# A change to a kernel

A Trainium2 kernel in raw Bass. Each change is traced through the code before it is run; then its result is given, and at the end why.

## The inputs

From the reference program:

~~~python
D_MODEL = 1024
BATCH = 1
SEQ = 512
DEPTH = 2
N_A_LAYERS = DEPTH // 2
N_B_LAYERS = DEPTH - N_A_LAYERS
D_SSM = D_MODEL
SSM_GROUP = 16
N_GROUPS = D_SSM // SSM_GROUP
STATE = 64
N_HEADS = 16
HEAD_DIM = 64
D_ATT = N_HEADS * HEAD_DIM
D_FF = 2816
CONV_W = 3
Q_BLOCK = 128
EPS = 1e-6
DT_MIN = 1e-3
DT_MAX = 1e-1
CTX_LEN = 256
GRID_W = 64
ROPE_BASE = 10000.0
GQA_HEADS = 8
GQA_KV_HEADS = 2
GQA_HEAD_DIM = 64
MLA_HEADS = 8
MLA_Q_RANK = 256
MLA_KV_RANK = 128
MLA_NOPE_DIM = 64
MLA_ROPE_DIM = 32
MLA_V_DIM = 64
ATTN_WIDTH = GQA_HEADS * GQA_HEAD_DIM + MLA_HEADS * MLA_V_DIM
ATTN_SPLITS = (GQA_HEADS * GQA_HEAD_DIM, GQA_KV_HEADS * GQA_HEAD_DIM, GQA_KV_HEADS * GQA_HEAD_DIM,
               MLA_Q_RANK, MLA_KV_RANK, MLA_ROPE_DIM, ATTN_WIDTH)
ATTN_IN = (GQA_HEADS + 2 * GQA_KV_HEADS) * GQA_HEAD_DIM + MLA_Q_RANK + MLA_KV_RANK + MLA_ROPE_DIM + ATTN_WIDTH
HY_WIDTH = D_MODEL
HY_ORDER = 2
HY_SHORT = 3
HY_BANDS = 16
HY_EMB = 1 + 2 * HY_BANDS
HY_FFN = 64
def setup_inputs(seed=0):
    out = dict(first_inputs(seed))
    for name, value in second_inputs(seed + 1).items():
        if name != "x":
            out[name + "_2"] = value
    return out
def setup_inputs(seed=0):
    import zlib
    import numpy as np
    out = dict(_drawn_inputs(seed))
    spreads = {}
    factors = {'norm_mix': 5.403,
     'norm_ffn': 2.794,
     'norm_kv': 5.363,
     'norm_final': 2.871,
     'ssm_a_re': 8.0,
     'ssm_b_re': 3.208,
     'ssm_b_im': 3.172,
     'ssm_c_re': 3.218,
     'ssm_c_im': 3.164,
     'ffn_conv_b': 8.0,
     'ctx_2': 3.129,
     'ada_b_2': 4.483,
     'norm_w_2': 4.952,
     'attn_q_norm_2': 8.0,
     'attn_k_norm_2': 8.0,
     'mla_q_norm_2': 8.0,
     'mla_kv_norm_2': 8.0,
     'hy_conv_b_2': 21.495,
     'hy_ffn_b1_2': 4.393,
     'hy_ffn_b2_2': 3.472,
     'hy_freq_2': 8.0}
    for name, (base, spread) in spreads.items():
        noise = np.random.default_rng([zlib.crc32(name.encode()), seed]).standard_normal(out[name].shape)
        drawn = base * np.exp(spread * noise) if base else spread * noise
        out[name] = __import__('jax').numpy.asarray(drawn.astype(out[name].dtype))
    for name, factor in factors.items():
        out[name] = (out[name] * factor).astype(out[name].dtype)
    return out
~~~

## The kernel

This version passes the check below. Parts that the changes do not touch are left out, as marked.

~~~python
from contextlib import ExitStack
import numpy as np
import concourse.bass as bass
from concourse import mybir
ALU = mybir.AluOpType
ACT = mybir.ActivationFunctionType
AX = mybir.AxisListType
F32 = mybir.dt.float32
F32R = mybir.dt.float32r
P = 128
D = 1024
KT = D // P
L = 512
LC = 256
LA = LC + L
F = 2816
FT = F // P
G, GS, ST = 64, 16, 64
GH = G // 2
CH = 8
NC_ = L // CH
# ... lines 22 to 24 left out
PANEL = 8 * 256
SLOTS = 4
HALF = KT * P
# ... lines 28 to 45 left out
MATS = {n: i for i, n in enumerate(("ident", "ones", "negtri", "negones", "blk", "rope", "later"))}
def build(nc, A, out):
    ctx = ExitStack()
    with ctx:
# ... lines 50 to 62 left out
        with nc.sbuf_tensor("Hb", [P, KT * L], F32) as Hb, nc.sbuf_tensor("ring", [P, SLOTS * PANEL], F32) as ring, \
                nc.sbuf_tensor("big", [P, BIG], F32) as big:
            pass
        with nc.sbuf_tensor("h_hi", [P, KT * L], F32R) as h_hi, nc.sbuf_tensor("raw", [P, 4 * HALF], F32) as raw, \
                nc.sbuf_tensor("h_lo", [P, KT * L], F32R) as h_lo, nc.sbuf_tensor("f_hi", [P, FT * L], F32R) as f_hi, \
                nc.sbuf_tensor("f_lo", [P, FT * L], F32R) as f_lo, nc.sbuf_tensor("w_hi", [P, 2 * HALF], F32R) as w_hi, \
                nc.sbuf_tensor("w_lo", [P, 2 * HALF], F32R) as w_lo, \
                nc.sbuf_tensor("ffn_buf", [P, BIG - 2 * FT * L - 4 * HALF], F32) as ffn_buf:
            pass
        with nc.sbuf_tensor("fore", [P, KT * L + SLOTS * PANEL + 26624], F32), \
                nc.sbuf_tensor("tail", [P, BIG - 26624], F32R) as tail:
            pass
        ctx.enter_context(nc.sbuf_tensor("rest", [P, KT * L + SLOTS * PANEL + BIG], F32))
# ... lines 76 to 78 left out
        def mat(n):
            return mats[:, MATS[n] * P:(MATS[n] + 1) * P]
        def col(n, i=0, r=P):
            return cols[0:r, COLS[n] + i:COLS[n] + i + 1]
        bank_full = [sem(f"bank_full{b}") for b in range(8)]
        bank_free = [sem(f"bank_free{b}") for b in range(8)]
        slot_full = [sem(f"slot_full{s}") for s in range(SLOTS)]
        raw_full = [sem(f"raw_full{s}") for s in range(4)]
        S = {n: sem(n) for n in (
# ... lines 88 to 94 stand in the diff
            "q_split", "k_split", "q_both0", "q_both1", "q_both2", "q_both3", "k_both",
            "w3_in", "conv_done", "lo_done", "k_rest", "q_low",
            "v_read",
            "neg_ready", "lat_hi", "lat_lo", "g_hi", "g_lo", "z_hi", "z_lo", "sp_hi", "sp_lo", "k_zeroed", "k_alone0", "k_alone1",
            "cols_in", "bc_in",
            "diag", "o2_part",
            "rope_in", "roped", "q_pe_in", "km_ready", "neg_max", "hid_in", "hid_ready", "dec_in", "absr", "abs_used", "abs_sum",
            "evod", "spec_out", "spec_in", "spec_read", "spec_used", "yw", "cs_ready",
            "zs_ready", "z_ready", "gate2", "out_done", "ctx_in", "dft_in", "result_out", "kpe_ready", "qkv_ready",
# ... lines 104 to 121 left out
        def ps(key, n=1):
            b = tile[key][0]
            return psum[:, b:b + n, :] if n > 1 else psum[:, b, :]
# ... lines 125 to 134 left out
        def panel(pe, src, kts, width=256):
            s = ring_turn[0] % slots_used[0]
            ring_turn[0] += 1
            loads.append([src, ring[:, s * PANEL:s * PANEL + kts * width], slot_full[s], occupant[s]])
            loaded[s] += 16
            pe.wait_ge(slot_full[s], loaded[s])
            return s, ring[:, s * PANEL:s * PANEL + kts * width].rearrange("p (k n) -> p k n", k=kts)
# ... lines 142 to 155 left out
        def half_panel(pe, src, kts):
# ... lines 157 to 159 left out
            loads.append([src, raw[:, (n % 4) * HALF:(n % 4) * HALF + kts * P], raw_full[n % 4], after])
# ... lines 161 to 180 left out
        SPLIT_AT = {n: KT * i for i, n in enumerate(("ffn0", "kv", "mix1", "ffn1", "nw1"))}
# ... lines 182 to 184 left out
        GATED_AT = (32, 34, 36, 38, 48, 56, 64)
        def sm_head(n):
            return 2 * (n // 8) + n % 2, (n // 2) % 4
        def values_read(n):
            p_ = n // 2
            return full(("o2", p_ // 2)) if p_ % 2 else (S["o2_part"], p_ // 2 + 1)
        block = ctx.enter_context(nc.Block())
        def bigv(at, w):
# ... lines 193 to 201 stand in the diff
        U = Hb[:, :].rearrange("p (g c) -> p g c", g=G)
        XST = bigv(XS, 65 * 64).rearrange("p (c r g) -> p c r g", c=65, r=2)
        CAR = bigv(CAO, 4608).rearrange("p (g j h) -> p g j h", g=GH, j=9)
        CAI = bigv(CAO + 4608, 4608).rearrange("p (g j h) -> p g j h", g=GH, j=9)
        BB = sq[:, 0:1024].rearrange("p (r g h) -> p r g h", r=2, g=GH)
        PW = sq[:, 1024:1600].rearrange("p (r j g) -> p r j g", r=2, j=9)
        RTMP = sq[:, 1600:1728].rearrange("p (a r g) -> p a r g", a=2, r=2)
        A8 = sq[:, 1728:1856].rearrange("p (a r g) -> p a r g", a=2, r=2)
        CC = scr[:, 0:1024].rearrange("p (r g h) -> p r g h", r=2, g=GH)
        CT = scr[:, 1024:2048].rearrange("p (r g h) -> p r g h", r=2, g=GH)
        BRAW = bigv(P2, 1024).rearrange("p (r g h) -> p r g h", r=2, g=GH)
        PTMP = bigv(P2 + 1024, 256).rearrange("p (r a g) -> p r a g", r=2, a=4)
        BB_PS = psum[:, 4:6, :].rearrange("p r (g h) -> p r g h", g=GH)
        BTMP = psum[:, 6:8, :].rearrange("p r (g h) -> p r g h", g=GH)
# ... lines 216 to 221 left out
        H_PARTS = {"ffn0": (LATE_HI, LATE_LO), "kv": (LATE_HI, LATE_LO), "mix1": (HHI, HLO), "ffn1": (HHI, HLO),
# ... lines 223 to 247 left out
        def ada_sums(j):
# ... lines 249 to 256 left out
        def half(h):
            return slice(64 * (h % 2), 64 * (h % 2) + 64)
# ... lines 259 to 266 left out
        SP_PARTS = ((512, ZW), (0, 512))
        K_ALONE = [[f_lo[:, 2304 + i * P:2304 + (i + 1) * P] for i in range(4)],
                   [v[:, at + i * P:at + (i + 1) * P] for v, at in ((f_lo, 2816), (h_lo, 3840)) for i in range(2)]]
        WT = [Hb[:, 0:ZW], Hb[:, ZW:2 * ZW], Hb[:, 2 * ZW:3 * ZW], ring[:, 2 * PANEL:2 * PANEL + ZW]]
# ... lines 271 to 277 left out
        QS = h_lo[:, :].rearrange("p (h t) -> p h t", h=8)
        Q_REST = h_hi[:, 2048:4096].rearrange("p (k t) -> p k t", k=4)
        PR = [sq[:, 0:LA], sq[:, LA:2 * LA], bigv(4096 + 4 * LA, LA)]
        QA = Hb[:, 2048:4096].rearrange("p (k t) -> p k t", k=4)
# ... lines 282 to 291 left out
        KPE = Hb[:, 0:LA]
# ... lines 293 to 379 left out
        def _(pe):
# ... lines 381 to 388 left out
            def sum_product(o, w, v, first, last):
                for j in range(4):
                    i = pe.matmul(o[32 * j:32 * j + 32, 0:P], w, v[:, j * P:(j + 1) * P], start=first, stop=last,
                                  skip_group_check=True)
# ... lines 393 to 417 left out
            def norm(name):
                src, n, m, _ = norm_src(name)
# ... lines 420 to 447 left out
            def lin(name, w, nb, src, kts=KT, wait=None, n=L, ms=2, x_base=None, beside=None):
                for p_ in range(nb):
                    s, wp = panel(pe, w[p_][:, :], kts)
                    for m in range(ms):
                        key = (name, ms * p_ + m)
                        o = take(pe, key, release=x_release(x_base, ms * p_ + m))
                        for k in range(kts):
                            if wait and p_ == 0 and m == 0:
                                wait(k)
                            i = pe.matmul(o[:, 0:n], wp[:, k, m * P:(m + 1) * P], src(k), start=k == 0,
# ... lines 458 to 486 left out
            for t in range(8):
                key = ("U", t)
# ... lines 489 to 493 left out
                for g_ in range(8):
                    for jp in range(2):
                        i = pe.matmul(o[jp * 64:jp * 64 + 64, g_ * 64:g_ * 64 + 64],
                                      UTM[:, 8 * t + g_, :, :].rearrange("p j h -> p (j h)"), mat("ident")[:, jp:P:2],
# ... lines 498 to 508 left out
            for t in range(8):
                key = ("V", t)
                o = take(pe, key)
                if t == 0:
                    for q in range(8):
                        pe.wait_ge(*free(("U", q)))
                    for q in range(16):
                        pe.wait_ge(*free(("bt", q)))
                for r in range(2):
                    for g_ in range(4):
                        for gh in range(2):
                            c0 = (r * 4 + g_) * 64
                            i = pe.matmul(o[gh * 64:gh * 64 + 64, c0:c0 + 64],
                                          BT[:, r, 4 * t + g_, gh * 64:gh * 64 + 64],
                                          U[:, gh * GH + 4 * t + g_, :], start=True, stop=True)
                fills(i, key)
            for t in range(8):
                key = ("K", t)
                o = take(pe, key)
                if t == 0:
                    pe.wait_ge(S["ca_ready"], 1)
                    pe.wait_ge(S["bbz_ready"], 3)
                for g_ in range(4):
                    for r, ca in enumerate((CAR, CAI)):
# ... lines 533 to 548 stand in the diff
                    for gh in range(2):
                        h0 = gh * 64
                        for r, ca in enumerate((CAR, CAI)):
                            i = pe.matmul(tiles[t][h0:h0 + 64, g_ * P:(g_ + 1) * P], XST[h0:h0 + 64, 0:64, r, gi],
                                          ca[h0:h0 + 64, gi, 1:9, :].rearrange("p j h -> p (j h)"),
                                          start=False, stop=r == 1, skip_group_check=True)
                fills(i, ("Y", t))
            for m in range(8):
                key = ("YT", m)
# ... lines 558 to 562 left out
                for jo in range(CH):
# ... lines 564 to 566 left out
            def lin_split(key_of, w, tiles, hi_wait, lo_wait, beside=None, x_base=None, h=(HHI, HLO), mid=None):
                h_of, l_of = [(lambda k, v=v: v[k] if isinstance(v, list) else v[:, k, :]) for v in h]
                for t in range(tiles):
                    key = key_of(t)
                    o = take(pe, key, release=x_release(x_base, t))
                    hi, lo = half_panel(pe, w[t][:, :], KT)
                    for k in range(KT):
                        if t == 0:
                            hi_wait(k)
                        pe.matmul(o, hi[:, k, :], h_of(k), start=k == 0, stop=False)
                        pe.matmul(o, lo[:, k, :], h_of(k), start=False, stop=False)
                    if mid:
                        mid(t)
                    for k in range(KT):
                        if t == 0:
                            lo_wait(k)
                        i = pe.matmul(o, hi[:, k, :], l_of(k), start=False, stop=k == KT - 1)
# ... lines 584 to 594 left out
            def ada_turn(j):
                key = ("ada", j)
                o = take(pe, key)
                pe.wait_ge(S["ada_sums"], j + 1)
                for v in range(1 + (j < 24)):
                    i = pe.transpose(o[:, v * P:(v + 1) * P], ada_sums(j)[:, v, :], mat("ident"))
                fills(i, key)
            def ffn(l):
# ... lines 603 to 607 left out
                for m in range(KT):
                    key = (f"down{l}", m)
                    o = take(pe, key, release=x_release(8 + 16 * l, m))
                    for kc in range(3):
                        kn = min(KT, FT - KT * kc)
                        hi, lo = half_panel(pe, A[f"ffn_w_down{l}"][m][:, kc * HALF:kc * HALF + kn * P], kn)
                        for k in range(kn):
# ... lines 615 to 617 left out
                            pe.matmul(o, hi[:, k, :], FHI[:, kk, :], start=kk == 0, stop=False)
                            pe.matmul(o, lo[:, k, :], FHI[:, kk, :], start=False, stop=False)
                            i = pe.matmul(o, hi[:, k, :], flo(l, kk), start=False, stop=kk == FT - 1)
# ... lines 621 to 635 left out
            for c in range(2):
                tiles = [take(pe, ("v", c, t)) for t in range(4)]
                for q in range(4):
                    hi, lo = half_panel(pe, A["kv_v"][4 * c + q][:, :], KT)
                    hi, lo = (w.rearrange("p k n -> p (k n)").rearrange("p (k n) -> p k n", k=2) for w in (hi, lo))
# ... lines 641 to 657 left out
            def scores(h):
                o = z_of(h)
                if h == 0:
                    keep_clock(8, 7)
                    pe.wait_ge(S["masks_ready"], 2)
# ... lines 663 to 669 left out
                for i in (1, 3, 2, 0):
# ... lines 671 to 674 left out
                    pe.matmul(zblk(o, i), KS[:, h, i * P:(i + 1) * P], Q_TWICE[h][:, i * P:L], start=i != 3, stop=False,
                              skip_group_check=True)
                    pe.matmul(zblk(o, i), K_ALONE[h % 2][i], Q_LOW[h // 2][:, i * P:L], start=False, stop=False,
                              skip_group_check=True)
                    m = pe.matmul(zblk(o, i)[:, 0:P], masks[:, 0, :], masks[:, 1, :], start=False, stop=False,
                                  skip_group_check=True)
# ... lines 681 to 683 left out
            def cumulate(h):
# ... lines 685 to 688 left out
                def tri(i, sp):
                    return pe.matmul(zblk(o, i), NEGTRI, sp[:, ZAT[i]:ZAT[i] + L - P * i], start=False, stop=True,
                                     skip_group_check=True)
# ... lines 692 to 709 left out
            def values(t, late):
# ... lines 711 to 720 left out
                for i in (1, 2, 3) if late else (0,):
                    for h in (2 * t, 2 * t + 1):
                        r = 64 * (h % 2)
                        m = pe.matmul(o[r:r + 64, i * P:L], VT[:, i, h * HD:(h + 1) * HD],
                                      WT[h % 4][:, ZAT[i]:ZAT[i] + L - P * i], start=i == 0, stop=i == 3,
                                      skip_group_check=True)
# ... lines 727 to 937 left out
            def z_turn(o_, hf):
                for t in range(4):
                    key = ("zt", o_, hf, t)
                    o = take(pe, key)
                    for c in range(4):
# ... lines 943 to 945 left out
                        p0 = t // 2 + 256 * (t % 2)
                        i = pe.transpose(o[:, c * P:(c + 1) * P], Z0[:, k, p0:p0 + 255:2], mat("ident"))
                    fills(i, key)
            def z_spectrum(o_, hf, f):
                u = 4 * o_ + 2 * hf + f
                for a, (tab, par) in enumerate(((FWDC, 0), (FWDC, 1), (FWDS, 0), (FWDS, 1))):
                    key = ("sp", u, a)
                    o = take(pe, key)
                    for t in range(2):
                        if f == 0 and a in (0, 1):
                            pe.wait_ge(*free(("zt", o_, hf, 2 * par + t)))
# ... lines 957 to 959 left out
            def z_back(o_, hf):
                keys = [("y", o_, 4 * hf + c) for c in range(4)]
                for f in range(2):
                    for c in range(4):
# ... lines 964 to 966 left out
                        if c == 0:
                            pe.wait_ge(S["yw"], 2 * (2 * o_ + hf) + f + 1)
# ... lines 969 to 1000 left out
        def _(sp):
            def put(dst, src, s):
                sp.dma_start(dst, src).then_inc(S[s], 16)
# ... lines 1004 to 1007 left out
            for n, (src, dst, landed, after) in enumerate(loads):
# ... lines 1009 to 1020 left out
                sp.dma_start(dst, src).then_inc(landed, 16)
# ... lines 1022 to 1026 left out
        def _(act):
            steps = [0]
            def step(i):
                i.then_inc(S["act_step"], 1)
                steps[0] += 1
            def own():
                act.wait_ge(S["act_step"], steps[0])
            n_used, n_x = [0], [0]
            def norm(name, ready=None, then=None, mid=None):
                src, n, _, d = norm_src(name)
# ... lines 1037 to 1063 left out
            def evac(key, dst, src=None, func=ACT.Copy, **kw):
                act.wait_ge(*full(key))
                frees(act.activation(dst, ps(key) if src is None else src, func, **kw), key)
# ... lines 1067 to 1117 left out
            act.wait_ge(S["dve_step"], 1)
# ... lines 1119 to 1138 left out
            for t in range(8):
                evac(("U", t), U[:, 8 * t:8 * t + 8, :].rearrange("p g c -> p (g c)"))
            for t in range(16):
                r, g = t // 8, (t % 8) * 4
                evac(("bt", t), BT[:, r, g:g + 4, :].rearrange("p g m -> p (g m)"), scale=1.0 - 2.0 * r)
            for t in range(8):
                key = ("V", t)
                act.wait_ge(*full(key))
                if t == 0:
                    act.wait_ge(*full(("U", 7)))
# ... lines 1149 to 1159 stand in the diff
                frees(act.activation(YTM[:, :, 64 * t:64 * t + 64].rearrange("p j (g h) -> p g j h", g=4),
                                     ps(key).rearrange("p (g j h) -> p g j h", g=4, j=CH), ACT.Gelu_apprx_tanh), key)
            split_hi(0)
            split_hi(1)
            for m in range(8):
                key = ("YT", m)
                act.wait_ge(*full(key))
                act.activation(HHI[:, m, :].rearrange("p (c j) -> p j c", j=CH),
                               ps(key).rearrange("p (j c) -> p j c", j=CH), ACT.Copy).then_inc(S["yt_hi"], 1)
            for m in range(8):
# ... lines 1170 to 1174 left out
                evac(("glu", 2 * m + 1), scr[:, (m % 2) * L:(m % 2 + 1) * L], func=ACT.Sigmoid)
# ... lines 1176 to 1248 left out
            def softplus(h):
# ... lines 1250 to 1259 left out
                for q, (lo, hi) in enumerate(SP_PARTS):
                    if h >= 1:
                        weights(h - 1, q)
                    act.activation(LN_[b][:, lo:hi], LN_[b][:, lo:hi], ACT.Ln, bias=1.0).then_inc(S["ln_ready"], 1)
            def weights(h, q):
# ... lines 1265 to 1267 left out
                lo, hi = SP_PARTS[q]
# ... lines 1269 to 1306 left out
            def small_squares(i):
                name = SMALL_NORMS[i]
                src, n, _, _ = norm_src(name)
# ... lines 1310 to 1368 left out
            def sm_evac(n):
                if n >= 4:
                    act.wait_ge(*values_read(n - 4))
                for c in range(1 + (n % 2 == 0)):
                    evac(("pt", n, c), PT[n % 4][:, 3 * c:3 * c + 3, :],
                         src=ps(("pt", n, c))[:, 0:384].rearrange("p (s n) -> p s n", s=3))
# ... lines 1375 to 1428 left out
            def z_turn(o_, hf):
                if 2 * o_ + hf:
                    act.wait_ge(*full(("sp", 4 * o_ + 2 * hf - 1, 3)))
# ... lines 1432 to 1440 left out
            def z_skip(o_, hf):
                act.wait_ge(*full(("zt", o_, hf, 3)))
                for k in range(4 * hf, 4 * hf + 4):
# ... lines 1444 to 1448 left out
            for n in range(32):
# ... lines 1450 to 1456 left out
                else:
# ... lines 1458 to 1463 left out
                    evac(("zg", t), SILU_G[t % 2], func=ACT.Silu)
# ... lines 1465 to 1480 left out
        def _(pool):
            steps = [0]
            def step(i):
                i.then_inc(S["pool_step"], 1)
                steps[0] += 1
            def own():
                pool.wait_ge(S["pool_step"], steps[0])
            pool.wait_ge(S["bc_in"], 32)
            pool.wait_ge(S["pw_ready"], 1)
            for j in range(9):
                wr, wi = (PW[:, r, j, :].rearrange("p (g a) -> p g a", a=1).broadcast_to([P, GH, GS]) for r in range(2))
# ... lines 1492 to 1495 left out
                step(pool.tensor_tensor(CAR[:, :, j, :], CAR[:, :, j, :], CT[:, 0, :, :], ALU.subtract))
# ... lines 1497 to 1502 left out
            for hf in range(2):
                pool.dma_start(scr[16 * hf:16 * hf + 16, 0:GH], A["ssm_d"][:, hf * GH:(hf + 1) * GH]).then_inc(S["d_in"], 16)
            pool.sem_inc(S["ca_ready"], 1)
            pool.wait_ge(*full(("bt", 15)))
            pool.memset(bigv(P1, 8192), 0.0).then_inc(S["t_zero"], 1)
            pool.wait_ge(S["d_in"], 32)
            eye = scr[0:32, 64:80]
            step(pool.tensor_tensor(eye, mat("ident")[0:32, 0:16], mat("ident")[0:32, 16:32], ALU.add))
            own()
            dg = CT[0:32, 0, :, :]
            pool.tensor_tensor(dg, eye.rearrange("p (a h) -> p a h", a=1).broadcast_to([32, GH, GS]),
                               scr[0:32, 0:GH].rearrange("p (g a) -> p g a", a=1).broadcast_to([32, GH, GS]), ALU.mult) \
                .then_inc(S["k_diag"], 1)
# ... lines 1516 to 1526 stand in the diff
                pool.tensor_tensor(lo, raw[:, (n % 4) * HALF:(n % 4) * HALF + w], hi.bitcast(F32), ALU.subtract) \
                    .then_inc(S["w_lo"], 1)
            def ada_load(j):
                if j >= 2:
                    pool.wait_ge(S["ada_sums"], j - 1)
                if j == ADA_UP:
                    pool.wait_ge(S["lo_done"], FT)
                pool.dma_start(ada_weights(j), A[f"ada_w{j // 24}"][j % 24][:, :].rearrange("p (k n) -> p k n", k=KT)) \
# ... lines 1535 to 1543 left out
            def other_half(sig, h, dst, src):
                pool.dma_start(dst[half(h + 1), :], src[half(h), :]).then_inc(S[sig], 16)
# ... lines 1546 to 1593 left out
            for a in range(2):
                own_, other = slice(64 * a, 64 * a + 64), slice(64 - 64 * a, 128 - 64 * a)
# ... lines 1596 to 1598 left out
            for t in range(4):
                for a in range(2):
                    own_, other = slice(64 * a, 64 * a + 64), slice(64 - 64 * a, 128 - 64 * a)
# ... lines 1602 to 1645 left out
        def _(dve):
            steps = [0]
            def step(i):
                i.then_inc(S["dve_step"], 1)
                steps[0] += 1
            def own():
                dve.wait_ge(S["dve_step"], steps[0])
            TT, TS, STT = dve.tensor_tensor, dve.tensor_scalar, dve.scalar_tensor_tensor
# ... lines 1654 to 1665 left out
            def norm(name, gain, dst, shift=None, sig="h_ready"):
                src, n, _, _ = norm_src(name)
                r = inv_rms(name)
                for k, s in enumerate(src):
                    if shift is None:
                        STT(dst(k), s, gain(k), r, ALU.mult, ALU.mult).then_inc(S[sig], 1)
                    else:
                        step(STT(dst(k), s, gain(k), r, ALU.mult, ALU.mult))
                        if k:
                            dve.wait_ge(S["dve_step"], steps[0] - 1)
                            TS(dst(k - 1), dst(k - 1), shift(k - 1), None, ALU.add).then_inc(S[sig], 1)
                if shift is not None:
                    own()
                    TS(dst(k), dst(k), shift(k), None, ALU.add).then_inc(S[sig], 1)
# ... lines 1680 to 1714 left out
            step(dve.memset(PW[:, 0, 0, :], 1.0))
            step(dve.memset(PW[:, 1, 0, :], 0.0))
            step(TT(PW[:, 0, 1, :], mag, cs, ALU.mult))
            step(TT(PW[:, 1, 1, :], mag, sn, ALU.mult))
            own()
            def bc(v, a):
                return v.rearrange("p (a g) -> p a g", a=1).broadcast_to([P, a, 32])
            t1, t2 = PTMP[:, 0, :, :], PTMP[:, 1, :, :]
            for w in (1, 2, 4):
                lo = slice(1, 1 + w)
                hi = slice(1 + w, 1 + 2 * w)
                step(TT(PW[:, 0, hi, :], PW[:, 0, lo, :], bc(PW[:, 0, w, :], w), ALU.mult))
                step(TT(t1[:, 0:w], PW[:, 1, lo, :], bc(PW[:, 1, w, :], w), ALU.mult))
                step(TT(PW[:, 1, hi, :], PW[:, 0, lo, :], bc(PW[:, 1, w, :], w), ALU.mult))
                step(TT(t2[:, 0:w], PW[:, 1, lo, :], bc(PW[:, 0, w, :], w), ALU.mult))
                own()
                step(TT(PW[:, 0, hi, :], PW[:, 0, hi, :], t1[:, 0:w], ALU.subtract))
                step(TT(PW[:, 1, hi, :], PW[:, 1, hi, :], t2[:, 0:w], ALU.add))
# ... lines 1733 to 1737 left out
            step(TS(am1, PW[:, 0, 1, :], -1.0, None, ALU.add))
# ... lines 1739 to 1743 left out
            step(TT(ta, PW[:, 1, 1, :], aim, ALU.mult))
            step(TT(fi, PW[:, 1, 1, :], are, ALU.mult))
# ... lines 1746 to 1748 left out
            step(TT(fi, fi, tb, ALU.subtract))
# ... lines 1750 to 1753 left out
            def bh(v):
                return v.rearrange("p (g a) -> p g a", a=1).broadcast_to([P, GH, GS])
            def cmul(dst, br, bi, wr, wi, tr, ti):
# ... lines 1757 to 1761 left out
                step(TT(dst[0], dst[0], tr, ALU.subtract))
# ... lines 1763 to 1768 left out
            for q, (s_, r_) in enumerate(((0, 0), (0, 0), (1, 1), (1, 1))):
                step(TS(A8[:, q // 2, q % 2, :], PW[:, s_, 8, :], -1.0 if q == 3 else 1.0, None, ALU.mult))
# ... lines 1771 to 1775 left out
            step(TS(BB[:, 1, :, :], BB[:, 1, :, :], -1.0, None, ALU.mult))
            BAv = BA[:, :, :, :].rearrange("p r g (j h) -> p r g j h", j=CH)
            for j in range(CH):
                cmul((BAv[:, 0, :, j, :], BAv[:, 1, :, j, :]), BB_PS[:, 0, :, :], BB_PS[:, 1, :, :], PW[:, 0, 7 - j, :],
                     PW[:, 1, 7 - j, :], BTMP[:, 0, :, :], BTMP[:, 1, :, :])
                own()
            dve.sem_inc(S["ba_ready"], 1)
            dve.wait_ge(S["consts_in"], 16)
            dve.tensor_copy(masks[:, 0, :], mat("ident")).then_inc(S["masks_ready"], 1)
            dve.tensor_copy(masks[:, 1, :], mat("later")).then_inc(S["masks_ready"], 1)
            dve.wait_ge(*full(("u", 3, 1)))
            dve.memset(ring[:, 2 * PANEL:3 * PANEL], 0.0).then_inc(S["bbz_ready"], 1)
            dve.wait_ge(S["bbz_ready"], 1)
            for hf in range(2):
# ... lines 1790 to 1807 stand in the diff
                o = 48 * l + (8 * part + k) * 2 + c
                return ada[:, o:o + 1]
            for m in range(8):
                key = ("YT", m)
                dve.wait_ge(*full(key))
                dve.wait_ge(S["yt_hi"], m + 1)
                frees(TT(HLO[:, m, :].rearrange("p (c j) -> p j c", j=CH), ps(key).rearrange("p (j c) -> p j c", j=CH),
                         HHI[:, m, :].bitcast(F32).rearrange("p (c j) -> p j c", j=CH), ALU.subtract), key)
            def add_square(name, k):
# ... lines 1817 to 1819 left out
                if name == "nw0":
# ... lines 1821 to 1823 left out
                    else:
                        TS(WEIGHTED, total, SUM_COLS[:, 0, 16:17], None, ALU.mult).then_inc(S["sq_sum"], 1)
# ... lines 1826 to 1833 left out
            def rest(name, k):
                hi, lo = H_PARTS[name]
                dve.wait_ge(S["h_hi"], SPLIT_AT[name] + k + 1)
                STT(lo[:, k, :], X[:, k, :], col(name, k), hi[:, k, :].bitcast(F32), ALU.mult, ALU.subtract) \
# ... lines 1838 to 1877 left out
            def ada_sum(j):
# ... lines 1879 to 1884 left out
                for k in range(KT):
                    for v in range(nv):
# ... lines 1887 to 1893 left out
                        if k == KT - 1 and v == nv - 1:
                            i.then_inc(S["ada_sums"], 1)
# ... lines 1896 to 1931 left out
            def norm_split(name, gain, shift, ks, r):
                at = SPLIT_AT[name]
                def split_h(k):
                    dve.wait_ge(S["h_hi"], at + k + 1)
                    TT(HLO[:, k, :], split_buf(name, k), HHI[:, k, :].bitcast(F32), ALU.subtract).then_inc(S["h_lo"], 1)
                for k in ks:
# ... lines 1938 to 1944 left out
                    TS(v, v, shift(k), None, ALU.add).then_inc(S["h_raw"], 1)
# ... lines 1946 to 1952 left out
            def ffn(l):
# ... lines 1954 to 1960 left out
                def gate_lo(m):
                    dve.wait_ge(S["gate_hi"], FT * l + m + 1)
                    TT(flo(l, m), SILU[:, m % 2, :], FHI[:, m, :].bitcast(F32), ALU.subtract).then_inc(S["lo_done"], 1)
# ... lines 1964 to 1991 left out
                def finish(m):
# ... lines 1993 to 2001 left out
                    if m == 6:
                        dve.wait_ge(*full(("rb", "ctx")))
                        for k in range(KT):
# ... lines 2005 to 2007 left out
                            TS(XC[:, k, :], XC[:, k, :], adac(0, 0, k, 1), None, ALU.add).then_inc(S["ctx_ready"], 1)
# ... lines 2009 to 2058 left out
            for h in range(HEADS + 3):
                if h < HEADS:
                    for q, (lo, hi) in enumerate(SP_PARTS):
# ... lines 2062 to 2068 left out
                        dve.tensor_copy(SPH[:, lo:hi], sp).then_inc(S["sp_hi"], 1)
                        dve.wait_ge(S["sp_hi"], n)
                        TT(SPL[:, lo:hi], sp, SPH[:, lo:hi].bitcast(F32), ALU.subtract).then_inc(S["sp_lo"], 1)
# ... lines 2072 to 2089 left out
            for k in range(KT):
                dve.wait_ge(S["lat_hi"], k + 1)
                TT(LAT_LO[k], HA[:, k, LC:LA], LAT_HI[k].bitcast(F32), ALU.subtract).then_inc(S["lat_lo"], 1)
# ... lines 2093 to 2101 left out
            for t in (4, 0, 1, 2, 3):
# ... lines 2103 to 2112 left out
                for a in range(2):
                    rr = slice(64 * a, 64 * a + 64)
                    v, hi, lo, sig = (QA[rr, t, :], QS[rr, 2 * t + a, :], Q_REST[rr, t, :], "q_split") if t < 4 else \
                        (KA2[rr, :], KH[rr, a, :], KL[rr, a, :], "k_split")
                    dve.tensor_copy(hi, v).then_inc(S[sig], 1)
                    dve.wait_ge(S[sig], 2 * a + 1 + (4 * t if t < 4 else 0))
                    TT(lo, v, hi.bitcast(F32), ALU.subtract).then_inc(S[sig], 1)
            def rope_queries(g):
                turned = scr[:, g * L:(g + 1) * L]
# ... lines 2122 to 2127 left out
                TT(QPE[g], QPE[g], turned, ALU.add).then_inc(S["roped"], 1)
            def rope_key():
                k_, turned = KPE[64:96, LC:LA], scr[64:96, 0:L]
# ... lines 2131 to 2134 left out
                TT(k_, k_, turned, ALU.add).then_inc(S["kpe_ready"], 1)
            def sm_max(n):
# ... lines 2137 to 2142 left out
                TS(small[:, 576 + n % 4:577 + n % 4], mx, -sm_scale(n), None, ALU.mult).then_inc(S["neg_max"], 1)
            def sm_inv(n):
# ... lines 2145 to 2150 left out
                TS(DIAG[:, n % 8, :], mat("ident"), inv, None, ALU.mult).then_inc(S["diag"], 1)
# ... lines 2152 to 2166 left out
            def gated_lo(t):
                dve.wait_ge(S["g_hi"], t + 1)
                dve.wait_ge(*full(("s", 31)))
                TT(HLO[:, t, :], G2[:, t, :], HHI[:, t, :].bitcast(F32), ALU.subtract).then_inc(S["g_lo"], 1)
# ... lines 2171 to 2185 left out
            def hidden_arg(i_):
# ... lines 2187 to 2201 left out
                TS(a, a, PI_SAFE, -PI_SAFE, ALU.min, ALU.max).then_inc(S["arg_ready"], 1)
            def hidden(m):
                if m - 1 in HID_BESIDE:
                    hidden_arg(HID_BESIDE.index(m - 1))
                if m in (4, 6):
                    dve.wait_ge(S["w3_in"], 16)
                    for u in (m - 4, m - 3):
                        f, b, a = FORTH[u][0:65, :], BACKW[u][0:65, :], APART[u][0:65, :]
                        TT(a, f, b, ALU.subtract).then_inc(S["w3_mixed"], 1)
                        dve.wait_ge(S["w3_mixed"], 2 * u + 1)
                        TT(f, f, b, ALU.add).then_inc(S["w3_mixed"], 1)
                if m == 7:
# ... lines 2214 to 2217 left out
                    for i, sign in enumerate((-1.0, 1.0)):
                        TS(FIRST[i][0:65, 0:1], HID[1][0:65, 0:1], sign, None, ALU.mult).then_inc(S["first_ready"], 1)
# ... lines 2220 to 2223 left out
            def filter_norm(u):
# ... lines 2225 to 2227 left out
                if u:
                    dve.wait_ge(S["dve_step"], inv_step[0])
# ... lines 2230 to 2308 left out
            def z_sums(u, after):
# ... lines 2310 to 2312 left out
                dve.wait_ge(S["dve_step"], after[0])
                step(TT(pr, pr, pq, ALU.subtract))
                real = steps[0]
                dve.wait_ge(S["dve_step"], after[1])
# ... lines 2317 to 2322 left out
                dve.wait_ge(S["dve_step"], real)
                step(TT(YW[:, f, 0, :], pr[:, 0], pr[:, 1], ALU.add))
                step(TT(YW[:, f, 1, :], pr[:, 0], pr[:, 1], ALU.subtract))
                dve.wait_ge(S["dve_step"], imag)
# ... lines 2327 to 2508 left out
~~~

## The check

Each version is built for the chip and then run in the instruction-level simulator with its race detector on. The run must end, and the outputs must be finite and agree with the reference within bounds. A version can fail by a data race, a semaphore race, a deadlock, NaN or inf, wrong values, a read of memory that it has not written, or a refusal by the build. The simulator fills memory that was never written with NaN and refuses most reads of bytes that still belong to an earlier tile.

## Change 1, to the kernel above

~~~diff
--- before.py
+++ after.py
@@ -88,7 +88,7 @@
             "consts_in", "x_in0", "x_in1", "x_in2", "x_in3", "ssm_in", "sq_ready", "sq_used", "h_ready", "x_ready",
             "dve_step", "act_step", "pool_step", "ssm_par_act", "ba_ready", "pw_ready", "hid_one", "d_in", "ada_in0",
             "ada_in1", "w_hi", "w_lo", "w_read", "h_raw", "yt_hi", "h_hi", "h_lo", "gate_hi", "ada_step",
-            "ada_sums", "masks_ready", "ca_ready", "bbz_ready", "x_states", "k_diag", "t_zero", "t_in", "t_in_pool",
+            "ada_sums", "masks_ready", "ca_ready", "bbz_ready", "x_states", "k_diag", "t_zero", "t_in0", "t_in1",
             "conv_base", "silu_ready", "ln_ready", "sp_raw", "cum_done", "s_lat",
             "rn_ready", "ctx_ready", "lat_scaled", "x_normed", "sq_sum",
             "ks_hi", "ks_both", "qs_hi", "qs_both", "qs_last",
@@ -193,9 +193,16 @@
             return big[:, at:at + w]
         P1, P2, XS, CAO = 0, 8192, 16384, 20544
         BA = bigv(P1, 8192).rearrange("p (r g m) -> p r g m", r=2, g=GH)
-        T = bigv(P1, 8192).rearrange("p (g m) -> p g m", g=G)
+        T = bigv(P1, 8192).rearrange("p (f j g h) -> p f j g h", f=2, j=CH, g=GH)
         BT = bigv(P2, 8192).rearrange("p (r g m) -> p r g m", r=2, g=GH)
-        KA = bigv(P2 + 4096, 4096).rearrange("p (g m) -> p g m", g=GH)
+        KA = bigv(P2 + 4096, 4096).rearrange("p (j g h) -> p j g h", j=CH, g=GH)
+        BLOCKS, SIZE = 4, NC_ // 4
+        AP = ring[:, 3 * PANEL:3 * PANEL + 2048].rearrange("p (a j r g) -> p a j r g", a=2, j=SIZE, r=2)
+        POWERS = bigv(P2, 1024).rearrange("p (r j g) -> p r j g", r=2, j=SIZE)
+        PROWS = bigv(P2 + 1024, 512).rearrange("p (a j g) -> p a j g", a=2, j=SIZE // 2)
+        LOCAL = bigv(P2 + 1536, 512).rearrange("p (a b r g) -> p a b r g", a=2, b=BLOCKS, r=2)
+        ADDED = [bigv(P2 + 2048 + 960 * i, 960).rearrange("p (j r g) -> p j r g", j=SIZE - 1, r=2) for i in range(2)]
+        TURNED = bigv(P2, 192).rearrange("p (b r g) -> p b r g", b=BLOCKS - 1, r=2)
         BBZ = ring[:, 2 * PANEL:3 * PANEL].rearrange("p (r g h) -> p r g h", r=2, g=GH)
         YTM = bigv(P2, 4096).rearrange("p (j n) -> p j n", j=CH)
         UTM = bigv(XS, 4096).rearrange("p (g j h) -> p g j h", g=G, j=4)
@@ -533,16 +540,13 @@
                         i = pe.matmul(o[0:32, g_ * P:(g_ + 1) * P], BBZ[:, r, 4 * t + g_, :],
                                       ca[:, 4 * t + g_, 0:8, :].rearrange("p j h -> p (j h)"), start=r == 0, stop=r == 1)
                 fills(i, key)
-            pe.wait_ge(S["t_in"], 128)
-            pe.wait_ge(S["t_in_pool"], 128)
             tiles = [take(pe, ("Y", t)) for t in range(8)]
-            for t in range(8):
-                for g_ in range(4):
-                    for gh in range(2):
-                        g = gh * GH + 4 * t + g_
-                        pe.matmul(tiles[t][gh * 64:gh * 64 + 64, g_ * P:(g_ + 1) * P], U[:, g, :], T[:, g, :],
-                                  start=g_ == 0, stop=False, skip_group_check=True)
-            pe.wait_ge(S["x_states"], 1)
+            for gh in range(2):
+                pe.wait_ge(S[f"t_in{gh}"], 128)
+                for t in range(8):
+                    for g_ in range(4):
+                        pe.matmul(tiles[t][gh * 64:gh * 64 + 64, g_ * P:(g_ + 1) * P], U[:, gh * GH + 4 * t + g_, :],
+                                  T[:, gh, :, 4 * t + g_, :], start=g_ == 0, stop=False, skip_group_check=True)
             for t in range(8):
                 for g_ in range(4):
                     gi = 4 * t + g_
@@ -1149,11 +1153,14 @@
                 frees(act.activation(XST[:, 1:65, :, 4 * t:4 * t + 4].rearrange("p c r g -> p r g c"),
                                      ps(key).rearrange("p (r g c) -> p r g c", r=2, g=4), ACT.Copy), key)
             for t in range(8):
-                evac(("K", t), KA[0:32, 4 * t:4 * t + 4, :].rearrange("p g m -> p (g m)"), src=ps(("K", t))[0:32, :])
+                evac(("K", t), KA[0:32, :, 4 * t:4 * t + 4, :].rearrange("p j g h -> p g j h"),
+                     src=ps(("K", t))[0:32, :].rearrange("p (g j h) -> p g j h", g=4, j=CH))
             act.wait_ge(S["t_zero"], 1)
             act.wait_ge(S["k_diag"], 2)
-            for j in range(CH):
-                act.dma_start(T[16 * j:16 * j + 16, 0:GH, 16 * j:P], KA[0:16, :, 0:P - 16 * j]).then_inc(S["t_in"], 16)
+            for hf in range(2):
+                for j in range(0, CH, 2):
+                    act.dma_start(T[16 * j:16 * j + 16, hf, j:CH, :, :], KA[16 * hf:16 * hf + 16, 0:CH - j, :, :]) \
+                        .then_inc(S[f"t_in{hf}"], 16)
             for t in range(8):
                 key = ("Y", t)
                 act.wait_ge(*full(key))
@@ -1516,11 +1523,12 @@
             for t in range(8):
                 pool.wait_ge(*free(("K", t)))
             pool.wait_ge(S["k_diag"], 1)
-            pool.tensor_tensor(KA[0:32, :, 0:16], KA[0:32, :, 0:16], dg, ALU.add).then_inc(S["k_diag"], 1)
+            pool.tensor_tensor(KA[0:32, 0, :, :], KA[0:32, 0, :, :], dg, ALU.add).then_inc(S["k_diag"], 1)
             pool.wait_ge(S["k_diag"], 2)
-            for j in range(CH):
-                pool.dma_start(T[16 * j:16 * j + 16, GH:G, 16 * j:P], KA[16:32, :, 0:P - 16 * j]) \
-                    .then_inc(S["t_in_pool"], 16)
+            for hf in range(2):
+                for j in range(1, CH, 2):
+                    pool.dma_start(T[16 * j:16 * j + 16, hf, j:CH, :, :], KA[16 * hf:16 * hf + 16, 0:CH - j, :, :]) \
+                        .then_inc(S[f"t_in{hf}"], 16)
             def split_lo(n):
                 pool.wait_ge(S["w_hi"], n + 1)
                 w, (hi, lo) = half_width[n], w_parts(n)
@@ -1790,18 +1798,62 @@
                 rr = slice(64 * hf, 64 * hf + 64)
                 dve.tensor_copy(BBZ[rr, :, :, 16 * hf:16 * hf + 16].rearrange("p r g h -> p (r g) h"),
                                 BB[rr, :, :, :].rearrange("p r g h -> p (r g) h")).then_inc(S["bbz_ready"], 1)
+            for r_ in range(2):
+                step(dve.tensor_copy(POWERS[:, r_, 0, :], PW[:, r_, 8, :]))
+            own()
+            for w in (1, 2, 4, 8):
+                lo, hi = slice(0, w), slice(w, 2 * w)
+                re, im = POWERS[:, 0, :, :], POWERS[:, 1, :, :]
+                p0, p1 = PROWS[:, 0, 0:w, :], PROWS[:, 1, 0:w, :]
+                step(TT(re[:, hi], re[:, lo], bc(re[:, w - 1, :], w), ALU.mult))
+                step(TT(p0, im[:, lo], bc(im[:, w - 1, :], w), ALU.mult))
+                step(TT(im[:, hi], re[:, lo], bc(im[:, w - 1, :], w), ALU.mult))
+                step(TT(p1, im[:, lo], bc(re[:, w - 1, :], w), ALU.mult))
+                own()
+                step(TT(re[:, hi], re[:, hi], p0, ALU.subtract))
+                step(TT(im[:, hi], im[:, hi], p1, ALU.add))
+                own()
+            for q, (s_, r_) in enumerate(((0, 0), (0, 1), (1, 0), (1, 1))):
+                step(TS(AP[:, s_, :, r_, :], POWERS[:, s_, :, :], -1.0 if q == 3 else 1.0, None, ALU.mult))
             dve.wait_ge(*full(("U", 7)))
             step(dve.memset(XST[:, 0, :, :], 0.0))
             for t in range(8):
                 dve.wait_ge(*free(("V", t)))
-            for c in range(1, NC_ - 1):
-                own()
-                step(TT(RTMP[:, 0, :, :], XST[:, c, :, :], A8[:, 0, :, :], ALU.mult))
-                step(TT(RTMP[:, 1, :, :], XST[:, c, ::-1, :], A8[:, 1, :, :], ALU.mult))
+            def first_power(a, n):
+                return AP[:, a, 0, :, :].rearrange("p r g -> p (r g)").rearrange("p (b n) -> p b n", b=1) \
+                    .broadcast_to([P, n, 64]).rearrange("p b (r g) -> p b r g", r=2)
+            for j in range(1, SIZE):
+                own()
+                before, x = XST[:, j - 1:64:SIZE, :, :], XST[:, j:64:SIZE, :, :]
+                step(TT(LOCAL[:, 0], before, first_power(0, BLOCKS), ALU.mult))
+                step(TT(LOCAL[:, 1], before[:, :, ::-1, :], first_power(1, BLOCKS), ALU.mult))
                 dve.wait_ge(S["dve_step"], steps[0] - 1)
-                step(TT(XST[:, c + 1, :, :], XST[:, c + 1, :, :], RTMP[:, 0, :, :], ALU.add))
-                own()
-                step(TT(XST[:, c + 1, :, :], XST[:, c + 1, :, :], RTMP[:, 1, :, :], ALU.add))
+                step(TT(x, x, LOCAL[:, 0], ALU.add))
+                own()
+                step(TT(x, x, LOCAL[:, 1], ALU.add))
+            for b in range(1, BLOCKS):
+                own()
+                last, x = XST[:, SIZE * b - 1, :, :], XST[:, SIZE * b + SIZE - 1, :, :]
+                step(TT(LOCAL[:, 0, 0], last, AP[:, 0, SIZE - 1, :, :], ALU.mult))
+                step(TT(LOCAL[:, 1, 0], last[:, ::-1, :], AP[:, 1, SIZE - 1, :, :], ALU.mult))
+                step(dve.tensor_copy(TURNED[:, b - 1], last[:, ::-1, :]))
+                dve.wait_ge(S["dve_step"], steps[0] - 2)
+                step(TT(x, x, LOCAL[:, 0, 0], ALU.add))
+                own()
+                step(TT(x, x, LOCAL[:, 1, 0], ALU.add))
+            for b in range(1, BLOCKS):
+                last = XST[:, SIZE * b - 1, :, :].rearrange("p r g -> p (r g)")
+                turned = TURNED[:, b - 1, :, :].rearrange("p r g -> p (r g)")
+                x = XST[:, SIZE * b:SIZE * b + SIZE - 1, :, :].rearrange("p j r g -> p j (r g)")
+                own()
+                for a, v in enumerate((last, turned)):
+                    step(TT(ADDED[a].rearrange("p j r g -> p j (r g)"),
+                            AP[:, a, 0:SIZE - 1, :, :].rearrange("p j r g -> p j (r g)"),
+                            v.rearrange("p (j n) -> p j n", j=1).broadcast_to([P, SIZE - 1, 64]), ALU.mult))
+                dve.wait_ge(S["dve_step"], steps[0] - 1)
+                step(TT(x, x, ADDED[0].rearrange("p j r g -> p j (r g)"), ALU.add))
+                own()
+                step(TT(x, x, ADDED[1].rearrange("p j r g -> p j (r g)"), ALU.add))
             own()
             dve.sem_inc(S["x_states"], 1)
             def adac(l, part, k, c=0):
~~~

### Trace

1. The hunks in order.
 - Semaphore list: `t_in` and `t_in_pool` become `t_in0` and `t_in1`; `x_states` stays.
 - Views: `T` becomes (f j g h), `KA` becomes (j g h). New views are `AP` (ring slot 3), and `POWERS`, `PROWS`, `LOCAL`, `ADDED`, `TURNED`, all in `big` from `P2`.
 - PE: the `Y` matmuls against `T` run per `gh` behind `t_in0`/`t_in1`; `pe.wait_ge(S["x_states"], 1)` is deleted.
 - ACT: the `K` evacuation is permuted; even `j` DMAs are issued for both halves.
 - Pool: the diagonal add goes to `KA[0:32, 0]`; odd `j` DMAs are issued for both halves.
 - DVE: the 62-step scan becomes powers of the step, a blocked scan, and carry corrections.

2. Do the new `T` counts meet? For `hf` = 0, ACT issues j = 0, 2, 4, 6 and Pool issues j = 1, 3, 5, 7. That is 8 DMAs of 16, so 128 on `t_in0`, and the same on `t_in1`. PE waits for 128 on each. Only the full total is awaited, so partial counts from DMAs in flight together cannot satisfy it. This closes.

3. Are the `T` shapes right? `T[16*j:16*j+16, hf, j:CH, :, :]` is [16, 8-j, 32, 16], and `KA[16*hf:16*hf+16, 0:CH-j, :, :]` is the same. At j = 7 both are [16, 1, 32, 16]. The old copy put `KA` columns 0:128-16j at columns 16j:128 of each group, which is a shift by j in the `j` index. The layouts agree. The moving operand `T[:, gh, :, 4t+g_, :]` is [128, 8, 16], 128 columns against an output of 128. The stationary `U[:, gh*GH+4t+g_, :]` is the group used before. `KA` sits at P2+4096..P2+8192, size 8*32*16 = 4096. The diagonal at j = 0 covers the old columns 0:16 of every group. These close.

4. Does the zeroing still cover `T`? `bigv(P1, 8192)` is memset after `full(("bt", 15))` and `t_zero` is awaited by ACT before its DMAs. Pool's own DMAs follow `k_diag` 2; the add that raises it stands after the memset on Pool and needs `K` evacuated, and Pool's memset writes P1. The completion of the memset against Pool's own DMAs is covered only through Pool's later own wait structure; the old code had the same Pool DMAs into the other half. Pool's `own()` after the `eye` step counts `pool_step`, and the memset increments `t_zero` instead, but the `eye` step stands after the memset on Pool, so that wait covers the memset too. The Trainium skill states that Pool instructions are not a barrier between Q7 cores, but the wait is there, so this closes.

5. Is the scan arithmetic right? `POWERS[0]` is the 8th power of A; w = 1, 2, 4, 8 fills entries 1, 2:4, 4:8, 8:16. Entry i is power i+1. `AP` for a = 1 holds im and -im, the same signs as `A8`. For j = 1 the rows are 0, 16, 32, 48 feeding 1, 17, 33, 49; for j = 15, rows 14, 30, 46, 62 feed 15, 31, 47, 63. Carries: rows 15, 31, 47 go with power 16 (index 15) into 31, 47, 63; each `last` is final when read. The correction for block 1 adds power j+1 of row 15 to rows 16..30. The sum matches the old recurrence up to row 63. Shapes hold: `first_power` gives [P, 4, 2, 32], three free dims. Values close, given clean memory.

6. Are the DVE-internal orders right? Each carry product pair is followed by `dve.wait_ge(S["dve_step"], steps[0] - 2)` after three steps, which admits the first product; `own()` then covers the rest. `TURNED` lies on `POWERS`' bytes, but is written after `own()` calls that cover the `AP` copies. This closes.

7. Who else uses `POWERS`' bytes at the time they are written? `POWERS` is `bigv(P2, 1024)` and `PROWS` is P2+1024..P2+1536. `BT` is `bigv(P2, 8192)`, so `BT[:, 0, 0:12, :]` covers P2..P2+1536. ACT writes `BT` in `evac(("bt", t), BT[:, r, g:g + 4, :]...)` and PE reads it in the `V` matmuls. The DVE power code follows the `BBZ` copies and stands before `dve.wait_ge(*full(("U", 7)))` and before the `free(("V", t))` waits. The printed wait ahead of it is `full(("u", 3, 1))`, then `bbz_ready`. Does that order the `bt` evacuations or the `V` reads?

8. On ACT the `bt` evacuations come after all eight `U` evacuations. `("V", 0)` waits on the frees of `U` and `bt`. DVE has waited for none of these at that point. The DVE writes to P2 therefore have no printed order against ACT's writes of `BT` for t = 0..2, nor against PE's `V` reads of them. The only link is `ba_ready`, which DVE raises before, pointing the wrong way: it lets `bt` start while DVE goes on. This is an unordered write pair on the same bytes.

9. What now orders the `XST` matmuls on PE? The read is `XST[h0:h0 + 64, 0:64, r, gi]`. Its writers are ACT's `V` evacuation, DVE's memset of row 0 and the DVE scan. The waits left before it are `take(pe, ("Y", t))` for the banks, and `t_in0`, `t_in1` at 128. Those trace back to the `K` evacuations, `k_diag`, `t_zero`, and for `K` itself `ca_ready` and `bbz_ready` 3. `bbz_ready` reaches 3 before the power code and the scan begin. None depends on the scan.

10. DVE still ends with `dve.sem_inc(S["x_states"], 1)`, but the context after the new `T` loop goes straight to `for t in range(8)`, `gi = 4 * t + g_` and the matmul. The waiter is gone and no replacement is printed. So PE may read row 63 or row 16 of `XST` while DVE adds into it.

11. Follow-on: `YTM` is `bigv(P2, 4096)`, written by ACT after `full(("Y", t))`. It overlaps `LOCAL` (P2+1536), `ADDED` (P2+2048..P2+3968) and `TURNED`. With `x_states` unawaited, `full(("Y", t))` no longer implies that the scan has ended, so these bytes are also unordered between ACT and DVE.

12. `AP` in ring slot 3 occupies 2048 elements, a whole panel. What reloads slot 3 depends on `slots_used` and `occupant`, whose lines are left out, so that is not judged.

13. Could a hang precede the race? All counts close in step 2, and removing a wait adds no cycle. New operands are SBUF, of equal dtype, with at most three free dims, so no refusal shows. NaN or wrong values would be consequences of the unordered accesses, which the race detector reports first. The findings rank: the unordered `POWERS`/`BT` writes of steps 7 and 8 are met earliest, and the `XST` read with no wait on the scan in steps 9 and 10 is certain from printed lines on every schedule. Both are data races in SBUF, so the forecast is a data race.

Verdict before the run: it fails with a data race (chance of passing: 3 in 100).

### Result

The version failed with a data race.

~~~text
RaceCondition: Single-core race (core 0)
WRITE(big) without proper synchronization with prior op READ(big) which is DVE instruction #134, but this WRITE is only synchronized with DVE instructions through #123.
Prior Instruction I-15190 : DVE TensorTensor out=[dt.float32@big_set+9472:[[29760, 128], [1, 32]]] in=[dt.float32@big_set+8704:[[29760, 128], [1, 32]], dt.float32@big_set+8192:[[29760, 128], [1, 32]]] op=AluOpType.mult  update:S[dve_step]++1
Current Instruction I-11447 : ACT Activation wait:S[bank_full1]>=6 out=[dt.float32@big_set+8192:[[29760, 128], [1, 512]]] in=[dt.float32@psum_set+512:[[4096, 128], [1, 512]], 0, 1, 0] func=ActivationFunctionType.Copy  update:S[bank_free1]++1
~~~

## Trying a fix

Steps 7 and 8 found it: DVE #134 is the `w` = 1 product from `POWERS` (8704, 8192) into `PROWS` (9472); ACT's write at 8192 is the `bt` evacuation into `BT`. Steps 9 to 11 name the second fault, the deleted `x_states` wait, mended here too.

~~~diff
--- before.py
+++ after.py
@@ -548,4 +548,5 @@
                         pe.matmul(tiles[t][gh * 64:gh * 64 + 64, g_ * P:(g_ + 1) * P], U[:, gh * GH + 4 * t + g_, :],
                                   T[:, gh, :, 4 * t + g_, :], start=g_ == 0, stop=False, skip_group_check=True)
+            pe.wait_ge(S["x_states"], 1)
             for t in range(8):
                 for g_ in range(4):
@@ -1799,4 +1800,6 @@
                 dve.tensor_copy(BBZ[rr, :, :, 16 * hf:16 * hf + 16].rearrange("p r g h -> p (r g) h"),
                                 BB[rr, :, :, :].rearrange("p r g h -> p (r g) h")).then_inc(S["bbz_ready"], 1)
+            for t in range(8):
+                dve.wait_ge(*free(("V", t)))
             for r_ in range(2):
                 step(dve.tensor_copy(POWERS[:, r_, 0, :], PW[:, r_, 8, :]))
@@ -1818,6 +1821,4 @@
             dve.wait_ge(*full(("U", 7)))
             step(dve.memset(XST[:, 0, :, :], 0.0))
-            for t in range(8):
-                dve.wait_ge(*free(("V", t)))
             def first_power(a, n):
                 return AP[:, a, 0, :, :].rearrange("p r g -> p (r g)").rearrange("p (b n) -> p b n", b=1) \
~~~

The frees of `V` follow the matmuls that read `BT`, so its writes and reads are over before `POWERS` is written. The restored wait orders the scan before the `XST` matmuls and before ACT writes `YTM`. No deadlock shows: `bbz_ready` is raised earlier and `V` needs nothing later from DVE. The main risk is `AP` in ring slot 3, whose reloads stand in left-out lines; a smaller one is the later read of `PW` in `sq`. Chance of passing: 77 in 100.

The patched version stopped with an error in the simulator.

~~~text
RuntimeError: Attempt to update semaphore #160 t_in0 in software dma but it must start at 0 and instead its value is 16
~~~

### A second try, on top of the first

The races of the first try are no longer reported, though the run may have stopped before some of them; a fault they hid now shows. The message says that a software DMA met `t_in0` at 16, where it must start at 0. Change 1 has ACT and Pool both raise `t_in0` and `t_in1`. ACT's first DMA had landed its 16 before Pool's first one on `t_in0`, and `t_in1` has the same mix. Step 2 counted only the total. The Trainium skill's DMA page asks for one dedicated semaphore that is 0 at first DMA use; the old `t_in` and `t_in_pool` had one issuer each. A repair can give each semaphore one issuer and keep a full count per half. ACT takes half 0, Pool half 1, eight DMAs each, so no semaphore is added.

~~~diff
--- before.py
+++ after.py
@@ -1159,8 +1159,6 @@
             act.wait_ge(S["t_zero"], 1)
             act.wait_ge(S["k_diag"], 2)
-            for hf in range(2):
-                for j in range(0, CH, 2):
-                    act.dma_start(T[16 * j:16 * j + 16, hf, j:CH, :, :], KA[16 * hf:16 * hf + 16, 0:CH - j, :, :]) \
-                        .then_inc(S[f"t_in{hf}"], 16)
+            for j in range(CH):
+                act.dma_start(T[16 * j:16 * j + 16, 0, j:CH, :, :], KA[0:16, 0:CH - j, :, :]).then_inc(S["t_in0"], 16)
             for t in range(8):
                 key = ("Y", t)
@@ -1527,8 +1525,6 @@
             pool.tensor_tensor(KA[0:32, 0, :, :], KA[0:32, 0, :, :], dg, ALU.add).then_inc(S["k_diag"], 1)
             pool.wait_ge(S["k_diag"], 2)
-            for hf in range(2):
-                for j in range(1, CH, 2):
-                    pool.dma_start(T[16 * j:16 * j + 16, hf, j:CH, :, :], KA[16 * hf:16 * hf + 16, 0:CH - j, :, :]) \
-                        .then_inc(S[f"t_in{hf}"], 16)
+            for j in range(CH):
+                pool.dma_start(T[16 * j:16 * j + 16, 1, j:CH, :, :], KA[16:32, 0:CH - j, :, :]).then_inc(S["t_in1"], 16)
             def split_lo(n):
                 pool.wait_ge(S["w_hi"], n + 1)
~~~

Only Pool raises `t_in1`, so it is 0 at Pool's first DMA, and only ACT raises `t_in0`. Eight DMAs of 16 give the 128 that PE awaits for each half, and every `j` of both halves is still copied. The waits for `T` stay per half and the number of semaphores is unchanged. What remains open is `AP` in ring slot 3, the reads of `PW`, and the scan's values, which the last run may not have reached. Chance of passing: 83 in 100.

The patched version passed the check.

The pass bears out the wait for the frees of `V` before `POWERS` is written, and the single issuer for each semaphore; the patched version was not run on a chip. The second try speaks of races no longer reported; only one race was ever reported, that between `BT` and `POWERS`. No run tested the `x_states` wait alone. The patch cures the faults, but it gives up computing the powers beside the `V` work and sharing each half between ACT and Pool.

## Why change 1 failed

The rule for the race, from the Trainium skill's architecture page, is that the engines run in parallel and unsynchronised access to the same memory is a real hazard. A chip could therefore read or leave wrong bytes in `POWERS` or `BT` (not run).

Before the change, the scan kept its scratch `RTMP` and `A8` in `sq`, outside `big`. The printed DVE use of `PTMP`, which does lie on `BT`'s bytes, stands before `dve.sem_inc(S["ba_ready"], 1)`; the uses of `BRAW` are left out.

The rule behind the stop of the first try is that a software DMA's semaphore is dedicated and must be 0 at first DMA use. The run shows the check that enforces it for software DMAs, which are the ones issued from Pool. Before the change `t_in` belonged to ACT and `t_in_pool` to Pool.

The trace in hindsight. Steps 7 and 8 decided the first run, and they hold. Step 8's link through `ba_ready` rested on a left-out wait.

Step 2 counted the total of 128 rightly, but its "This closes" is false: the two engines may not share `t_in0` and `t_in1`. Step 13 is false in "New operands are SBUF", since the permuted `src=ps(("K", t))[0:32, :]` is a PSUM operand, and "All counts close in step 2" missed the stop by the simulator.

The missing scan wait of steps 9 to 11 is real by the printed lines but was never reported; the patched version restores the wait. The passing run accepts `AP` in slot 3, left open in step 12.

To carry over. When a change places scratch in bytes that another view reuses, compare the ranges and find the signal that releases them to the other engine; any use placed after that signal needs its own order. When it moves DMAs between semaphores, check who raises each one as well as the total.
